# A change to a kernel

A Trainium2 kernel in raw Bass for eight cores. Each change is traced through the code before it is run; then its result is given, and at the end why.

## The inputs

From the reference program:

~~~python
D_MODEL = 1024
BATCH = 8
SEQ = 2048
DEPTH = 1
DA_HEADS = 4
DA_HEAD_DIM = 64
DA_V_DIM = 2 * DA_HEAD_DIM
RET_HEADS = 4
RET_QK_DIM = 64
RET_V_DIM = 128
RET_CHUNK = 128
Q_BLOCK = 128
D_FF = 2816
ROPE_THETA = 10000.0
EPS = 1e-6
N_MOD = 9
DA_QK_W = DA_HEADS * 2 * DA_HEAD_DIM
DA_V_W = DA_HEADS * DA_V_DIM
RET_QK_W = RET_HEADS * RET_QK_DIM
RET_V_W = RET_HEADS * RET_V_DIM
IN_SPLITS = (DA_QK_W, DA_QK_W, DA_V_W, RET_QK_W, RET_QK_W, RET_V_W, RET_V_W, D_MODEL, D_MODEL)
IN_WIDTH = 2 * DA_QK_W + DA_V_W + 2 * RET_QK_W + 2 * RET_V_W + 2 * D_MODEL
def setup_inputs(seed: int = 0) -> dict:
    key = jax.random.key(seed)
    ks = jax.random.split(key, 32)
    f32 = jnp.float32
    L = DEPTH
    D = D_MODEL
    def nrm(k, shape, scale):
        return jax.random.normal(k, shape, f32) * scale
    def gain(k, shape):
        return 1.0 + 0.05 * jax.random.normal(k, shape, f32)
    base_logit = jnp.log(2.0 ** (5.0 + jnp.arange(RET_HEADS, dtype=f32)) - 1.0)
    offset = jax.random.randint(ks[2], (BATCH, 1), 0, 1024, dtype=jnp.int32)
    positions = jnp.arange(SEQ, dtype=jnp.int32)[None, :] + offset
    return {
        'x': nrm(ks[0], (BATCH, SEQ, D), 1.0),
        'c': nrm(ks[1], (BATCH, D), 1.0),
        'positions': positions,
        'w_ada': nrm(ks[3], (L, D, N_MOD * D), D ** -0.5),
        'b_ada': nrm(ks[4], (L, N_MOD * D), 0.02),
        'norm_ffn1': gain(ks[5], (L, D)),
        'ffn1_w1': nrm(ks[6], (L, D, D_FF), D ** -0.5),
        'ffn1_w3': nrm(ks[7], (L, D, D_FF), D ** -0.5),
        'ffn1_w2': nrm(ks[8], (L, D_FF, D), D_FF ** -0.5),
        'norm_mix': gain(ks[9], (L, D)),
        'w_in': nrm(ks[10], (L, D, IN_WIDTH), D ** -0.5),
        'b_merge': nrm(ks[11], (L, 2, D), 0.02),
        'da_q_gain': gain(ks[12], (L, DA_HEAD_DIM)),
        'da_k_gain': gain(ks[13], (L, DA_HEAD_DIM)),
        'da_lambda_q1': nrm(ks[14], (L, DA_HEAD_DIM), 0.1),
        'da_lambda_k1': nrm(ks[15], (L, DA_HEAD_DIM), 0.1),
        'da_lambda_q2': nrm(ks[16], (L, DA_HEAD_DIM), 0.1),
        'da_lambda_k2': nrm(ks[17], (L, DA_HEAD_DIM), 0.1),
        'da_subln': gain(ks[18], (L, DA_V_DIM)),
        'ret_decay_f': base_logit[None] + nrm(ks[19], (L, RET_HEADS), 0.1),
        'ret_decay_b': base_logit[None] + nrm(ks[20], (L, RET_HEADS), 0.1),
        'ret_norm': gain(ks[21], (L, RET_V_DIM)),
        'w_branch_a': nrm(ks[22], (L, DA_V_W, D), DA_V_W ** -0.5),
        'w_branch_r': nrm(ks[23], (L, RET_V_W, D), RET_V_W ** -0.5),
        'w_out': nrm(ks[24], (L, D, D), D ** -0.5),
        'norm_ffn2': gain(ks[25], (L, D)),
        'ffn2_w1': nrm(ks[26], (L, D, D_FF), D ** -0.5),
        'ffn2_w3': nrm(ks[27], (L, D, D_FF), D ** -0.5),
        'ffn2_w2': nrm(ks[28], (L, D_FF, D), D_FF ** -0.5),
    }
~~~

## The kernel

This version passes the check below. Parts that the changes do not touch are left out, as marked.

~~~python
import math
import numpy as np
import concourse.bass as bass
import concourse.mybir as mybir
from concourse.bass_utils import run_bass_kernel_spmd
F32 = mybir.dt.float32
BF16 = mybir.dt.bfloat16
I32 = mybir.dt.int32
AF = mybir.ActivationFunctionType
ALU = mybir.AluOpType
AX = mybir.AxisListType
D = 1024
S = 2048
NB = 8
DFF = 2816
NCH = D // 128
NFC = DFF // 128
NT = S // 128
EPS = 1e-6
INW = 5120
LAM_INIT = 0.8 - 0.6 * math.exp(-0.3 * 0)
PI_LO = 3.1415925
TWO_PI = 2.0 * math.pi
CW1 = 6.28125
CW2 = TWO_PI - 6.28125
DSIZE = {F32: 4, BF16: 2, I32: 4}
class Sig:
    def __init__(self, nc, name, table):
        self.sem = nc.alloc_semaphore(name)
        self.n = 0
        self.now = {}
        self.known = table.get(name)
    def up(self, key=None, by=1):
        self.n += by
        self.now[key] = self.n
        return by
    def at(self, key):
        return 1 if self.known is None else self.known[key]
def write_program(nc, table):
    sigs = {}
    def sig(name):
        sigs[name] = Sig(nc, name, table)
        return sigs[name]
    def din(name, shape, dt=F32):
        return nc.dram_tensor(name, list(shape), dt, kind="ExternalInput").ap()
    x_d = din("xT", [D, S])
    out_d = nc.dram_tensor("outT", [D, S], F32, kind="ExternalOutput").ap()
# ... lines 48 to 67 left out
    arena = nc.alloc_sbuf_tensor('arena', [128, 207 * 256], F32)
    pp = [nc.alloc_psum_tensor('pp%d' % i, [128, 1024], F32) for i in range(4)]
    def view(off, dtype, shape, parts=128):
        n = math.prod(shape)
        es = DSIZE[dtype]
        assert off % 4 == 0 and off + n * es <= 207 * 1024, (off, shape)
        ap = arena.bitcast(dtype)[0:parts, off // es: off // es + n]
        if len(shape) == 2:
            ap = ap.rearrange("p (a b) -> p a b", a=shape[0])
        elif len(shape) == 3:
            ap = ap.rearrange("p (a b c) -> p a b c", a=shape[0], b=shape[1])
        elif len(shape) == 4:
            ap = ap.rearrange("p (a b c d) -> p a b c d", a=shape[0], b=shape[1], c=shape[2])
        return ap
    def ps(i, a=0, b=512):
        return pp[i // 2][:, (i % 2) * 512 + a:(i % 2) * 512 + b]
    def ps_bf4(i):
        base = (i % 2) * 1024
        return pp[i // 2].bitcast(BF16)[:, base:base + 512]
    def chunk(n):
        return slice(n * 128, (n + 1) * 128)
    K = 1024
    OFF_CONST = 64 * K
    OFF_FREE = 70 * K
    XT = view(0, F32, [NCH, S])
    at = [OFF_CONST]
    def const(dtype, shape):
        v = view(at[0], dtype, shape)
        at[0] += math.prod(shape) * DSIZE[dtype]
        return v
    ONESF = const(F32, [128]); IDB = const(BF16, [128])
    MOD = const(F32, [72]); BADA = const(F32, [72]); GAINS = const(F32, [24])
    CT = const(F32, [NCH]); SC = const(F32, [NCH])
    NA = const(F32, [24]); HG = const(F32, [24]); EPSC = const(F32, [1])
    BLKF = const(F32, [128]); RMB = const(BF16, [128]); INV = const(F32, [2]); SGN = const(F32, [1])
    GQK = const(F32, [2]); GSUB = const(F32, [1]); GRC = const(F32, [1]); DEC = const(F32, [12])
    BM = const(F32, [16]); LGN = const(F32, [12]); LG = const(F32, [12])
    ET = const(F32, [128]); DG = const(F32, [128]); XE = const(F32, [2, 128]); JV = const(F32, [2])
    GAM = const(F32, [4]); ZET = const(F32, [8])
    NLAM = const(F32, [1]); LTMP = const(F32, [8])
    assert at[0] <= OFF_FREE
    ADP = [view(OFF_FREE + 16 * K + i * 4 * K, F32, [1024]) for i in range(11)]
    ADP += [view(OFF_FREE + 84 * K + i * 4 * K, F32, [1024]) for i in range(5)]
    ACCA = [view(OFF_FREE + 122 * K + i * 4 * K, F32, [1024]) for i in range(2)]
    ADS = [view(OFF_FREE + 126 * K + i * 4 * K, F32, [1024]) for i in range(2)]
    HTG = view(OFF_FREE, BF16, [NCH, 1024])
    GT = view(OFF_FREE + 16 * K, BF16, [NFC, 1024])
# ... lines 115 to 117 left out
    O_SCR = OFF_FREE + 106 * K
    SL = [view(O_SCR + i * 2 * K, F32, [512]) for i in range(2)]
    FSQ = [view(O_SCR + 4 * K + i * 2 * K, F32, [512]) for i in range(2)]
    FRS = [view(O_SCR + 8 * K + i * 2 * K, F32, [512]) for i in range(2)]
    FTM = [view(O_SCR + 12 * K + i * 2 * K, F32, [512]) for i in range(2)]
    O_RT = OFF_FREE + 32 * K
    O_RQ = OFF_FREE + 48 * K
    O_OA = O_RQ + 25088
    O_Y = O_OA + 16 * K
    O_W = O_Y + 16 * K
    O_SC = O_W + 12 * K
    HT = view(OFF_FREE, BF16, [NCH, S])
    OAT = view(O_OA, BF16, [4, S])
    YT = view(O_Y, BF16, [4, S])
    WS = [view(O_W + i * 4 * K, BF16, [NCH, 256]) for i in range(3)]
    LQK = view(O_RQ, F32, [256]); PRD = view(O_RQ + K, F32, [128])
    POSI = view(O_RQ, I32, [S]); POSF = view(O_RQ + 8 * K, F32, [S])
    KI = view(O_RQ + 16 * K, I32, [S]); WM = view(O_RQ + 16 * K, F32, [S])
    COS = view(O_RT, F32, [S]); SIN = view(O_RT + 8 * K, F32, [S])
# ... lines 137 to 140 left out
    QT = view(O_Y, BF16, [2, S])
# ... lines 142 to 146 left out
    KT = view(O_RQ + 8 * K, BF16, [2, S])
    VA = view(O_RQ + 16 * K, BF16, [NT, 2, 130])
    PT = view(O_RQ, BF16, [3, 2, 512])
    ACS = view(O_SC, F32, [8, 129])
    T1e = view(O_SC + 5 * K, F32, [4, 128]); Oe = view(O_SC + 7 * K, F32, [4, 128]); ONe = view(O_SC + 9 * K, BF16, [4, 128])
    RC = view(O_SC + 10 * K, F32, [4, 2]); RL = view(O_SC + 10 * K + 32, F32, [4]); RSE = view(O_SC + 10 * K + 64, F32, [4])
    RQT = view(O_Y, BF16, [2, S]); RKT = view(O_Y + 8 * K, BF16, [2, S])
    VR = view(O_RQ, BF16, [NT, 512]); SG = view(O_SC, BF16, [NT, 512]); RB = view(O_RT, BF16, [NT, 4, 128])
    MK = view(O_RQ + 16 * K, F32, [2, 2, 128]); XI = view(O_RQ + 18 * K, F32, [2, 2, 128])
    ST = [view(O_RQ + (20 + 2 * i) * K, F32, [4, 128]) for i in range(2)]
    JR = view(O_RQ + 20 * K, F32, [4, 128]); YG = view(O_RQ + 22 * K, BF16, [2, 4, 128])
    SSR = view(O_RQ + 24 * K, F32, [2, 4]); RSR = view(O_RQ + 24 * K + 64, F32, [2, 4])
    O_PQ = O_SC + 16 * K
    KZ = view(O_PQ, BF16, [2, 8, 64]); PR = view(O_PQ, BF16, [2, 2, 256])
    QX = [view(O_W + (6 + 2 * i) * K, BF16, [2, 2, 2, 128]) for i in range(2)]
    MG = view(O_RT, BF16, [NCH, S])
    MWA = [view(O_W + i * 6 * K, BF16, [NCH, 128]) for i in range(2)]
    MWR = [view(O_W + i * 6 * K + 2 * K, BF16, [NCH, 128]) for i in range(2)]
    MBA = [view(O_W + i * 6 * K + 4 * K, BF16, [4, 128]) for i in range(2)]
    MBR = [view(O_W + i * 6 * K + 5 * K, BF16, [4, 128]) for i in range(2)]
    SA = [view(O_SC + i * 2 * K, F32, [512]) for i in range(2)]
    SR = [view(O_SC + 4 * K + i * 2 * K, F32, [512]) for i in range(2)]
    M1 = [view(O_SC + 8 * K + i * 2 * K, F32, [512]) for i in range(2)]
    M2 = [view(O_SC + 12 * K + i * 2 * K, F32, [512]) for i in range(2)]
    WO = [view(O_W + i * 4 * K, BF16, [NCH, 256]) for i in range(2)]
    class Scr:
        def __init__(self, off, ntok):
            self.SQ = view(off, F32, [ntok])
            self.RS = view(off + 4 * ntok, F32, [ntok])
            self.TM = [view(off + 8 * ntok + i * 4 * ntok, F32, [ntok]) for i in range(2)]
    m_scr = Scr(O_SC, 512)
    CON, CONB, CON2 = sig('const_loaded'), sig('constb_loaded'), sig('const2_loaded')
    WAL = [[sig('wada_loaded%d_%d' % (g, k)) for k in range(NCH)] for g in range(2)]
    WSTL = [sig('wada_staged%d' % i) for i in range(2)]
    XL = [[sig('x_loaded%d_%d' % (h, c)) for c in range(NCH)] for h in range(2)]
    W13L = [sig('w13_loaded%d' % i) for i in range(3)]
    W2L = [sig('w2_loaded%d' % i) for i in range(2)]
    LQL, POL = sig('lqk_loaded'), sig('pos_loaded')
    WSL = [sig('win_loaded%d' % i) for i in range(3)]
    MWL = [sig('mw_loaded%d' % i) for i in range(2)]
    WOL = [sig('wout_loaded%d' % i) for i in range(2)]
    OST = sig('out_stored')
    SIC, ADA, EPC, MODS = sig('silu_c'), sig('ada_mm'), sig('eps_set'), sig('mod_step')
    ADV = sig('ada_scaled')
    FAD = sig('ffn_norm_add')
    NSQ, NSS = sig('norm_square'), sig('norm_sum')
    NAD = sig('norm_add_mix')
    NLN, NRS, NMU, HTD = sig('norm_ln'), sig('norm_rs'), sig('norm_mult'), sig('norm_ht')
    UPA, UPB, SIL, GLU, DWN, RES = (sig('up_a'), sig('up_b'), sig('silu'), sig('glu'), sig('down'), sig('residual'))
    LAMD, LAMA, ROD, ROA = sig('lam_dve'), sig('lam_act'), sig('rope_dve'), sig('rope_act')
    ZMM, ZSQ, ZSS, ZLN, ZRS, ZQN, ZCP = (sig('z_mm'), sig('z_square'), sig('z_sum'), sig('z_ln'), sig('z_rs'),
# ... lines 198 to 200 left out
    MSD = sig('qz_va_set')
    VMM, VCA, VCD, GCA = sig('v_mm'), sig('v_copied_act'), sig('v_copied_dve'), sig('gate_silu')
    SMM, EXP, PVM = sig('score_mm'), sig('exp'), sig('pv_mm')
    ACD, EPD, EPA = sig('acc_copied'), sig('epi_dve'), sig('epi_act')
    OTP, OCD = sig('o_transposed'), sig('o_copied')
    RSD, RSA = sig('ret_setup_dve'), sig('ret_setup_act')
    RTK, RKZ, RKV, RSC, RRB = (sig('ret_kt'), sig('ret_kz'), sig('ret_kv'), sig('ret_state'), sig('ret_state_bf'))
    RSM, RMK, RQX, RPV = sig('ret_score'), sig('ret_masked'), sig('ret_qx'), sig('ret_pv')
    RQZ = sig('ret_qx_zero')
    RSQ, RRD, RLN, RRS = sig('ret_square'), sig('ret_reduce'), sig('ret_ln'), sig('ret_rs')
    RYG, RTR, RYT = sig('ret_gated'), sig('ret_transposed'), sig('ret_done')
    MGA, MGB, MGC, MGD = sig('mg_a'), sig('mg_b'), sig('mg_ga'), sig('mg_gr')
    MSA, MSR, MM1, MM2, MMG = sig('mg_sa'), sig('mg_sr'), sig('mg_m1'), sig('mg_m2'), sig('merged')
    WOM = sig('wout_mm')
    def block_of(w_d, i, shape):
        return w_d[i * 128:(i + 1) * 128, :].rearrange("p (c n) -> p c n", c=shape)
    def win_block(c0, w):
        return win_d[c0 * D:(c0 + w) * D].rearrange("(p c n) -> p c n", p=128, c=NCH)
    x_v = x_d.rearrange("(c p) s -> p c s", p=128)
    o_v = out_d.rearrange("(c p) s -> p c s", p=128)
    w1_d, w3_d, w2_d = (f1w1_d, f2w1_d), (f1w3_d, f2w3_d), (f1w2_d, f2w2_d)
    def tok(g):
        return slice(g * 512, (g + 1) * 512)
    def sp_prologue(sp):
# ... lines 225 to 237 left out
    def sp_ada(sp):
        for i in range(2 * NCH, 9 * NCH):
            g, k = i // NCH, i % NCH
            if i >= 2 * NCH + 2:
                sp.wait_ge(ADV.sem, ADV.at(((i - 2) // NCH, (i - 2) % NCH)))
            elif i == 2 * NCH:
                sp.wait_ge(ADA.sem, ADA.at(1))
            sp.dma_start(out=ADS[i % 2], in_=wada_d[i * 128:(i + 1) * 128, :]).then_inc(
                WSTL[i % 2].sem, WSTL[i % 2].up((g, k), 16))
    def act_x_loads(act):
        for c in range(NCH):
            act.dma_start(out=XT[:, c, 0:1024], in_=x_v[:, c, 0:1024]).then_inc(XL[0][c].sem, XL[0][c].up('in', 16))
    def pool_prologue(pool):
        pool.dma_start(out=IDB, in_=ident_d).then_inc(CONB.sem, CONB.up('all', 16))
        pool.dma_start(out=RMB, in_=rmat_d).then_inc(CONB.sem, CONB.up('all', 16))
    def act_prologue(act):
        act.wait_ge(CON.sem, CON.at('all'))
        act.activation(out=SC, in_=CT, func=AF.Silu).then_inc(SIC.sem, SIC.up('silu'))
# ... lines 256 to 275 left out
    def ada_ps(g):
        return ps(5, 0, 8) if g == 1 else ps(7, 0, 8)
    def pe_ada(pe, g):
        pe.wait_ge(ADV.sem, ADV.at((g, NCH - 1)))
        acc = ACCA[g] if g < 2 else ACCA[0]
        for j in range(8):
            mm = pe.matmul(ada_ps(g)[:, j:j + 1], lhsT=acc[:, j * 128:(j + 1) * 128], rhs=ONESF[:, 0:1],
                           start=True, stop=True)
        mm.then_inc(ADA.sem, ADA.up(g))
# ... lines 285 to 301 left out
    ADA_PLACES = ([(0, 'u', i) for i in range(1, 2 * NFC, 2)] + [(0, 'd', i) for i in range(2 * NCH) if i % 5 != 4]
                  + [(1, 'u', i) for i in range(0, 2 * NFC - 2, 2)])
    assert len(ADA_PLACES) == 7 * NCH
    ADA_TERM = {place: (2 + i // NCH, i % NCH) for i, place in enumerate(ADA_PLACES)}
    ADA_SUM = {(tg, kind, i + 2): g for (tg, kind, i), (g, k) in ADA_TERM.items() if k == NCH - 1}
    def dve_ada(dve, place):
        if place in ADA_SUM:
            dve_mod(dve, ADA_SUM[place])
        if place in ADA_TERM:
            dve_ada_term(dve, *ADA_TERM[place])
# ... lines 312 to 326 left out
    def act_norm_scale(act, u, n, dst):
        for c in range(NCH):
            act.wait_ge(NMU.sem, NMU.at((u, c)))
            act.activation(out=dst(c), in_=u_tm(u, c), func=AF.Identity, scale=NA[:, n * 8 + c:n * 8 + c + 1],
                           bias=MOD[:, 3 * n * 8 + c:3 * n * 8 + c + 1]).then_inc(HTD.sem, HTD.up((u, c)))
    def u_tm(u, c):
        return m_scr.TM[c % 2]
    def add_squares(eng, u, scr):
        for c in range(1, NCH):
            eng.wait_ge(NSQ.sem, NSQ.at((u, c)))
            if c >= 2:
                eng.wait_ge(NAD.sem, NAD.at((u, c - 1)))
            eng.tensor_tensor(out=scr.SQ, in0=scr.SQ, in1=scr.TM[c % 2], op=ALU.add).then_inc(
                NAD.sem, NAD.up((u, c)))
    def pe_norm(pe, u, ng, scr):
        pe.wait_ge(NAD.sem, NAD.at((u, NCH - 1)))
        for i in range(ng):
            pe.matmul(ps(6 + i % 2), lhsT=ONESF, rhs=scr.SQ[:, i * 512:(i + 1) * 512], start=True,
                      stop=True).then_inc(NSS.sem, NSS.up((u, i)))
    def dve_norm_mult(dve, u, g0, ng, scr):
        dve.wait_ge(NRS.sem, NRS.at((u, ng - 1)))
        for c in range(NCH):
            if c >= 2:
                dve.wait_ge(HTD.sem, HTD.at((u, c - 2)))
            dve.tensor_tensor(out=scr.TM[c % 2], in0=XT[:, c, g0 * 512:(g0 + ng) * 512], in1=scr.RS,
                              op=ALU.mult).then_inc(NMU.sem, NMU.up((u, c)))
    def x_ready(eng, n, g, c):
        if n == 0:
            eng.wait_ge(XL[g // 2][c].sem, XL[g // 2][c].at('in'))
        else:
            eng.wait_ge(RES.sem, RES.at((1, c, g)))
    def act_square(act, n, g, c):
        x_ready(act, n, g, c)
        if c:
            if c >= 3:
                act.wait_ge(FAD.sem, FAD.at((n, g, c - 2)))
            elif g % 2:
                act.wait_ge(FAD.sem, FAD.at((n, g - 1, NCH - 1)))
        dst = FSQ[g % 2] if c == 0 else FTM[c % 2]
        act.activation(out=dst, in_=XT[:, c, tok(g)], func=AF.Square).then_inc(NSQ.sem, NSQ.up(((n, g), c)))
    def dve_square_add(dve, n, g, c):
        dve.wait_ge(NSQ.sem, NSQ.at(((n, g), c)))
        if c >= 2:
            dve.wait_ge(FAD.sem, FAD.at((n, g, c - 1)))
        dve.tensor_tensor(out=FSQ[g % 2], in0=FSQ[g % 2], in1=FTM[c % 2], op=ALU.add).then_inc(
            FAD.sem, FAD.up((n, g, c)))
    def pe_square_sum(pe, n, g):
        pe.wait_ge(FAD.sem, FAD.at((n, g, NCH - 1)))
        if g % 2:
            pe.wait_ge(NLN.sem, NLN.at(((n, g - 1), 0)))
        pe.matmul(ps(6), lhsT=ONESF, rhs=FSQ[g % 2], start=True, stop=True).then_inc(NSS.sem, NSS.up(((n, g), 0)))
    def act_rs(act, n, g):
        act.wait_ge(NSS.sem, NSS.at(((n, g), 0)))
        if g >= 2:
            act.wait_ge(NMU.sem, NMU.at(((n, g - 2), NCH - 1)))
        act.activation(out=FRS[g % 2], in_=ps(6), func=AF.Ln, scale=1.0 / D, bias=EPSC).then_inc(
            NLN.sem, NLN.up(((n, g), 0)))
        act.wait_ge(NLN.sem, NLN.at(((n, g), 0)))
        act.activation(out=FRS[g % 2], in_=FRS[g % 2], func=AF.Exp, scale=-0.5).then_inc(
            NRS.sem, NRS.up(((n, g), 0)))
    def dve_normed(dve, n, g, c):
        i = (g % 2) * NCH + c
        if c == 0:
            dve.wait_ge(NRS.sem, NRS.at(((n, g), 0)))
            dve.wait_ge(FAD.sem, FAD.at((n, g | 1, NCH - 1)))
        if i >= 2:
            pg, pc = (g, c - 2) if c >= 2 else (g - 1, NCH - 2 + c)
            dve.wait_ge(HTD.sem, HTD.at(((n, pg), pc)))
        dve.tensor_tensor(out=FTM[c % 2], in0=XT[:, c, tok(g)], in1=FRS[g % 2], op=ALU.mult).then_inc(
            NMU.sem, NMU.up(((n, g), c)))
    def act_modulate(act, n, g, c):
        act.wait_ge(NMU.sem, NMU.at(((n, g), c)))
        act.activation(out=HTG[:, c, (g % 2) * 512:(g % 2 + 1) * 512], in_=FTM[c % 2], func=AF.Identity,
                       scale=NA[:, n * 8 + c:n * 8 + c + 1],
                       bias=MOD[:, 3 * n * 8 + c:3 * n * 8 + c + 1]).then_inc(HTD.sem, HTD.up(((n, g), c)))
    def pool_ffn(pool, n):
        i = n // 2
        for tg in range(2):
            for j in range(11):
                sl = j % 3
                if j >= 3:
                    pool.wait_ge(UPB.sem, UPB.at((n, tg, (j - 3) * 2 + 1, 1)))
                elif tg:
                    pool.wait_ge(UPB.sem, UPB.at((n, 0, (9 + sl if sl < 2 else 8) * 2 + 1, 1)))
                elif n:
                    pool.wait_ge(RES.sem, RES.at((1, NCH - 1, 3)))
                elif j == 1:
                    pool.wait_ge(WAL[1][4].sem, WAL[1][4].at('in'))
                for dst, src in ((W1s[sl], w1_d[i]), (W3s[sl], w3_d[i])):
                    pool.dma_start(out=dst, in_=block_of(src, j, NCH)).then_inc(
                        W13L[sl].sem, W13L[sl].up((n, tg, j), 16))
            for j in range(4):
                sl = j % 2
                if j >= 2:
                    pool.wait_ge(DWN.sem, DWN.at((n, tg, (j - 2) * 2 + 1, 1)))
                elif tg:
                    pool.wait_ge(DWN.sem, DWN.at((n, 0, (j + 2) * 2 + 1, 1)))
                elif n == 0:
                    pool.wait_ge(ADV.sem, ADV.at((1, NCH - 1)))
                for a, b in ((0, 6), (6, 11), (11, 17), (17, 22)):
                    pool.dma_start(out=W2s[sl][:, a:b, :], in_=block_of(w2_d[i], j, NFC)[:, a:b, :]).then_inc(
                        W2L[sl].sem, W2L[sl].up((n, tg, j), 16))
    def pe_ffn(pe, n):
# ... lines 430 to 436 left out
        for tg in range(2):
            for m in range(2 * NFC):
# ... lines 439 to 444 left out
                if m >= 2:
                    pe.wait_ge(GLU.sem, GLU.at((n, tg, f - 1, half)))
                elif tg:
                    pe.wait_ge(GLU.sem, GLU.at((n, 0, NFC - 1, half)))
                for k in range(NCH):
# ... lines 450 to 479 left out
    def act_ffn(act, n):
# ... lines 481 to 493 left out
        for tg in range(2):
            for m in range(2 * NFC):
                f, half, q = m // 2, m % 2, m % 2
                act.wait_ge(UPA.sem, UPA.at((n, tg, f, half)))
                if m >= 2:
                    act.wait_ge(GLU.sem, GLU.at((n, tg, f - 1, half)))
                elif tg:
                    act.wait_ge(GLU.sem, GLU.at((n, 0, NFC - 1, half)))
                act.activation(out=SL[q], in_=ps(2 * q), func=AF.Silu).then_inc(SIL.sem, SIL.up((n, tg, f, half)))
# ... lines 503 to 510 left out
    def dve_ffn(dve, n):
# ... lines 512 to 523 left out
        for tg in range(2):
# ... lines 525 to 537 left out
            for d in range(NCH):
                for half in range(2):
                    g = tg * 2 + half
                    dve.wait_ge(DWN.sem, DWN.at((n, tg, d, half)))
                    dve.scalar_tensor_tensor(out=XT[:, d, tok(g)], in0=ps(4 + half),
                                             scalar=HG[:, n * 8 + d:n * 8 + d + 1], in1=XT[:, d, tok(g)],
                                             op0=ALU.mult, op1=ALU.add).then_inc(RES.sem, RES.up((n, d, g)))
                    if n == 0:
# ... lines 546 to 551 left out
    def act_mixer_norm(act):
        for g in range(4):
            def x_ready(eng, c, g=g):
                eng.wait_ge(RES.sem, RES.at((0, c, g)))
# ... lines 556 to 561 left out
            if g == 0:
                act.wait_ge(DWN.sem, DWN.at((0, 1, NCH - 1, 1)))
                act.wait_ge(MODS.sem, MODS.at(('na', 1)))
            act_norm_scale(act, (1, g), 1, lambda c, g=g: HT[:, c, tok(g)])
    def pool_mixer_norm(pool):
        for g in range(4):
            add_squares(pool, (1, g), m_scr)
    def pe_mixer_norm(pe):
        for g in range(4):
            if g == 0:
                pe.wait_ge(NLN.sem, NLN.at(((0, 3), 0)))
            pe_norm(pe, (1, g), 1, m_scr)
    def dve_mixer_norm(dve):
        for g in range(4):
            dve_norm_mult(dve, (1, g), g, 1, m_scr)
    def sp_lam(sp):
        sp.wait_ge(DWN.sem, DWN.at((0, 1, NCH - 1, 1)))
        sp.dma_start(out=LQK, in_=lqk_d).then_inc(LQL.sem, LQL.up('all', 16))
# ... lines 580 to 600 left out
    def act_lam(act):
        act.wait_ge(CON2.sem, CON2.at('all'))
        act.wait_ge(LAMD.sem, LAMD.at('sum'))
        act.activation(out=LTMP[:, 2:4], in_=LTMP[:, 0:2], func=AF.Exp).then_inc(LAMA.sem, LAMA.up('exp'))
        act.activation(out=LGN, in_=DEC, func=AF.Exp, scale=-1.0).then_inc(LAMA.sem, LAMA.up('elgn'))
        act.wait_ge(LAMA.sem, LAMA.at('elgn'))
        act.activation(out=LGN, in_=LGN, func=AF.Ln, bias=1.0).then_inc(LAMA.sem, LAMA.up('lgn'))
    def sp_tables(sp, br):
        if br == 0:
            sp.wait_ge(LAMD.sem, LAMD.at('sum'))
        else:
            sp.wait_ge(PVM.sem, PVM.at((1, 1, 3, NT - 1)))
        sp.dma_start(out=POSI, in_=pos_d).then_inc(POL.sem, POL.up(br, 16))
    def dve_tables(dve, br):
        def step(ins, key):
            ins.then_inc(ROD.sem, ROD.up((br, key)))
            dve.wait_ge(ROD.sem, ROD.at((br, key)))
# ... lines 618 to 634 left out
    def act_tables(act, br):
        act.wait_ge(ROD.sem, ROD.at((br, 'sx')))
        act.activation(out=SIN, in_=SIN, func=AF.Sin, scale=SGN[:, 0:1]).then_inc(ROA.sem, ROA.up((br, 'sin')))
        act.wait_ge(ROD.sem, ROD.at((br, 'cx')))
        act.activation(out=COS, in_=COS, func=AF.Sin).then_inc(ROA.sem, ROA.up((br, 'cos')))
    LOADS = [('q', 0), ('k', 0), ('v', 0), ('q', 1), ('k', 1), ('v', 1),
             ('rq', 0), ('rk', 0), ('rq', 1), ('rk', 1), ('rv', 0), ('rv', 1), ('rg', 0), ('rg', 1)]
    COL = {'q': (0, 256), 'k': (512, 256), 'v': (1024, 256), 'rq': (1536, 128), 'rk': (1792, 128),
           'rv': (2048, 256), 'rg': (2560, 256)}
    SLOT = {load: i % 3 for i, load in enumerate(LOADS)}
    CHUNKS = {load: (2 if load[0] in 'qk' else 1) for load in LOADS if load[0][-1] in 'qk'}
    def last_mm(load):
        if load in CHUNKS:
            return ZMM, (load, CHUNKS[load] - 1, 3)
        return VMM, (load, NT - 1)
    def pool_win(pool, load):
        i = LOADS.index(load)
        sl = SLOT[load]
        c0, w = COL[load[0]]
        c0 += load[1] * w
        if i >= 3:
            mm, key = last_mm(LOADS[i - 3])
            pool.wait_ge(mm.sem, mm.at(key))
        elif i == 0:
            pool.wait_ge(DWN.sem, DWN.at((0, 1, NCH - 1, 1)))
        pool.dma_start(out=WS[sl][:, :, 0:w], in_=win_block(c0, w)).then_inc(WSL[sl].sem, WSL[sl].up(load, 16))
    def pair_units(pr):
        return [(load, hl, g) for load in (('q', pr), ('k', pr)) for hl in range(2) for g in range(4)]
    ZBANK = (0, 1, 6)
    def pe_qk_product(pe, us, pr, i):
        load, hl, g = us[i]
        sl = SLOT[load]
# ... lines 667 to 670 left out
        if i >= 3:
            pe.wait_ge(ZQN.sem, ZQN.at(us[i - 3]))
        elif pr:
            pe.wait_ge(OCD.sem, OCD.at((0, 1, 3)))
        for k in range(NCH):
            mm = pe.matmul(ps(ZBANK[i % 3]), lhsT=WS[sl][:, k, hl * 128:(hl + 1) * 128], rhs=HT[:, k, tok(g)],
                           start=(k == 0), stop=(k == NCH - 1))
        mm.then_inc(ZMM.sem, ZMM.up(us[i]))
# ... lines 679 to 712 left out
    def dve_qk(dve, pr):
# ... lines 714 to 716 left out
        for i in range(len(us) + 1):
# ... lines 718 to 722 left out
            if i >= 1:
                u, b = us[i - 1], (i - 1) % 2
                load, hl, g = u
                dve.wait_ge(ZRO.sem, ZRO.at(u))
                dve.tensor_tensor(out=ZDb[b], in0=ps(4 + b), in1=SIN[:, tok(g)], op=ALU.mult).then_inc(
                    ZT2.sem, ZT2.up(u))
                dve.wait_ge(ZT1P.sem, ZT1P.at(u))
                dve.wait_ge(ZT2.sem, ZT2.at(u))
                dst = QT if load[0] == 'q' else KT
                dve.tensor_tensor(out=dst[:, hl, tok(g)], in0=ZCb[b], in1=ZDb[b], op=ALU.add).then_inc(
                    ZQK.sem, ZQK.up(u))
    def pool_qk(pool, pr, load):
        for i, u in enumerate(pair_units(pr)):
            if u[0][0] == load:
                if pr == 0 and i == 0:
                    pool.wait_ge(ROA.sem, ROA.at((0, 'cos')))
                pool.wait_ge(ZQN.sem, ZQN.at(u))
                pool.tensor_tensor(out=ZCb[i % 2], in0=ZNb[:, i % 2, :], in1=COS[:, tok(u[2])], op=ALU.mult).then_inc(
                    ZT1P.sem, ZT1P.up(u))
    RET_UNITS = [((z, pr), 0, g) for pr in range(2) for z in ('rq', 'rk') for g in range(4)]
    def pe_rqk(pe):
        us = RET_UNITS
        for i in range(len(us) + 1):
            if i < len(us):
# ... lines 747 to 752 left out
                for k in range(NCH):
                    mm = pe.matmul(ps(i % 3), lhsT=WS[sl][:, k, 0:128], rhs=HT[:, k, tok(g)], start=(k == 0),
                                   stop=(k == NCH - 1))
                mm.then_inc(ZMM.sem, ZMM.up(us[i]))
# ... lines 757 to 762 left out
    def act_rqk(act):
        us = RET_UNITS
        for i, u in enumerate(us):
            act.wait_ge(ZMM.sem, ZMM.at(u))
            if i >= 2:
                act.wait_ge(ZQK.sem, ZQK.at(us[i - 2]))
            act.copy(out=ZNb[:, i % 2, :], in_=ps(i % 3)).then_inc(ZCP.sem, ZCP.up(u))
    def pool_rqk(pool):
        pool.wait_ge(ROA.sem, ROA.at((1, 'cos')))
        for i, u in enumerate(RET_UNITS):
            pool.wait_ge(ZCP.sem, ZCP.at(u))
            pool.tensor_tensor(out=ZCb[i % 2], in0=ZNb[:, i % 2, :], in1=COS[:, tok(u[2])], op=ALU.mult).then_inc(
                ZT1P.sem, ZT1P.up(u))
            if u[2] == 3:
                pool_win(pool, LOADS[LOADS.index(u[0]) + 3])
    def dve_rqk(dve):
        dve.wait_ge(ROA.sem, ROA.at((1, 'cos')))
        for i, u in enumerate(RET_UNITS):
            load, _, g = u
            dve.wait_ge(ZRO.sem, ZRO.at(u))
            dve.tensor_tensor(out=ZDb[i % 2], in0=ps(3 + i % 2), in1=SIN[:, tok(g)], op=ALU.mult).then_inc(
                ZT2.sem, ZT2.up(u))
            dve.wait_ge(ZT1P.sem, ZT1P.at(u))
            dve.wait_ge(ZT2.sem, ZT2.at(u))
            dst = RQT if load[0] == 'rq' else RKT
            dve.tensor_tensor(out=dst[:, load[1], tok(g)], in0=ZCb[i % 2], in1=ZDb[i % 2], op=ALU.add).then_inc(
                ZQK.sem, ZQK.up(u))
    def pe_tokens(pe, load):
        sl = SLOT[load]
        pe.wait_ge(WSL[sl].sem, WSL[sl].at(load))
        for tt in range(NT):
            b = tt % 2
            if tt >= 2:
                cp = GCA if load[0] == 'rg' else (VCA if b == 0 else VCD)
                pe.wait_ge(cp.sem, cp.at((load, tt - 2)))
            elif load == ('rg', 1):
                pe.wait_ge(GCA.sem, GCA.at((('rg', 0), NT - 2 + b)))
            elif load == ('rg', 0) or load == ('rv', 1):
                cp = VCA if b == 0 else VCD
                pe.wait_ge(cp.sem, cp.at((('rv', 1 if load[0] == 'rg' else 0), NT - 2 + b)))
            elif load != ('v', 0):
                pe.wait_ge(OCD.sem, OCD.at((0 if load == ('v', 1) else 1, 1, 3)))
            for k in range(NCH):
                mm = pe.matmul(ps(6 + b, 0, 256), lhsT=HT[:, k, tt * 128:(tt + 1) * 128], rhs=WS[sl][:, k, 0:256],
                               start=(k == 0), stop=(k == NCH - 1))
            mm.then_inc(VMM.sem, VMM.up((load, tt)))
    def act_tokens(act, load):
        if load[0] == 'rg':
            act.wait_ge(ZQK.sem, ZQK.at(RET_UNITS[-1]))
            for tt in range(NT):
                act.wait_ge(VMM.sem, VMM.at((load, tt)))
                act.activation(out=SG[:, tt, load[1] * 256:(load[1] + 1) * 256], in_=ps(6 + tt % 2, 0, 256),
                               func=AF.Silu).then_inc(
                    GCA.sem, GCA.up((load, tt)))
            return
        for tt in range(0, NT, 2):
            act.wait_ge(VMM.sem, VMM.at((load, tt)))
            act.copy(out=v_dst(load, tt), in_=v_src(load, 0)).then_inc(VCA.sem, VCA.up((load, tt)))
    def dve_tokens(dve, load):
        for tt in range(1, NT, 2):
            dve.wait_ge(VMM.sem, VMM.at((load, tt)))
            dve.tensor_copy(out=v_dst(load, tt), in_=v_src(load, 1)).then_inc(VCD.sem, VCD.up((load, tt)))
    def v_dst(load, tt):
        return VA[:, tt, :, 0:128] if load[0] == 'v' else VR[:, tt, load[1] * 256:(load[1] + 1) * 256]
    def v_src(load, b):
        src = ps(6 + b, 0, 256)
        return src.rearrange("p (h d) -> p h d", h=2) if load[0] == 'v' else src
    DA_STEPS = [(hl, qg, kt) for hl in range(2) for qg in range(4) for kt in range(NT)]
    DA_RS, DA_OUT = 9, 11
    def pe_da_scores(pe, pr, i):
        hl, qg, kt = DA_STEPS[i]
        if i >= 2:
            pe.wait_ge(EXP.sem, EXP.at((pr,) + DA_STEPS[i - 2]))
        elif i == 0:
            pe.wait_ge(ZQK.sem, ZQK.at((('k', pr), 1, 3)))
        for m in range(2):
            rows = slice(m * 64, (m + 1) * 64)
            mm = pe.matmul(ps(2 * (i % 2) + m), lhsT=KT[rows, hl, chunk(kt)], rhs=QT[rows, hl, tok(qg)],
                           start=True, stop=True)
        mm.then_inc(SMM.sem, SMM.up((pr, hl, qg, kt)))
# ... lines 843 to 857 left out
    def pe_da_out(pe, pr, hl, qg):
        pe.wait_ge(EPD.sem, EPD.at((pr, hl, qg, 'out')))
        for qt in range(4):
            tr = pe.transpose(ps_bf4(7)[:, chunk(qt)], ONe[:, qt, :], IDB)
        tr.then_inc(OTP.sem, OTP.up((pr, hl, qg)))
    def pe_da(pe, pr):
        n = len(DA_STEPS)
        pe_da_scores(pe, pr, 0)
        pe_da_scores(pe, pr, 1)
        for i in range(n):
            if i + 2 < n:
                pe_da_scores(pe, pr, i + 2)
            pe_da_pv(pe, pr, i)
            if i >= NT and i % NT == DA_OUT:
                pe_da_out(pe, pr, *DA_STEPS[i - NT][:2])
        pe_da_out(pe, pr, 1, 3)
    def act_da_rs(act, pr, hl, qg):
        u = (pr, hl, qg)
        act.wait_ge(EPD.sem, EPD.at(u + ('ss',)))
        act.activation(out=RSE, in_=RSE, func=AF.Ln, scale=1.0 / 128, bias=EPSC).then_inc(EPA.sem, EPA.up(u + ('ln',)))
        act.wait_ge(EPA.sem, EPA.at(u + ('ln',)))
        act.activation(out=RSE, in_=RSE, func=AF.Exp, scale=-0.5).then_inc(EPA.sem, EPA.up(u + ('rs',)))
    def act_da(act, pr):
        for i, (hl, qg, kt) in enumerate(DA_STEPS):
            if i >= NT and kt == DA_RS:
                act_da_rs(act, pr, *DA_STEPS[i - NT][:2])
            act.wait_ge(SMM.sem, SMM.at((pr, hl, qg, kt)))
            if i >= 3:
                act.wait_ge(PVM.sem, PVM.at((pr,) + DA_STEPS[i - 3]))
            act.activation(out=PT[:, i % 3, :, :], in_=pp[i % 2].rearrange("p (m c) -> p m c", m=2), func=AF.Exp,
                           scale=0.125).then_inc(EXP.sem, EXP.up((pr, hl, qg, kt)))
        act_da_rs(act, pr, 1, 3)
    def dve_da(dve, pr):
        for hl in range(2):
            for qg in range(4):
                u = (pr, hl, qg)
                def step(ins, key):
                    ins.then_inc(EPD.sem, EPD.up(u + (key,)))
                    dve.wait_ge(EPD.sem, EPD.at(u + (key,)))
# ... lines 897 to 916 left out
                dve.wait_ge(OTP.sem, OTP.at(u))
                dve.tensor_scalar(out=OAT[:, pr * 2 + hl, tok(qg)], in0=ps_bf4(7), scalar1=GSUB[:, 0:1], scalar2=None,
                                  op0=ALU.mult).then_inc(OCD.sem, OCD.up(u))
    def dve_da_ones(dve, pr):
        dve.memset(VA[:, :, :, 128:130], 1.0).then_inc(MSD.sem, MSD.up(('va', pr)))
# ... lines 922 to 937 left out
    def act_ret_setup(act):
        act.wait_ge(RSD.sem, RSD.at('fb'))
        act.activation(out=MK4, in_=MK4, func=AF.Exp).then_inc(RSA.sem, RSA.up('mask'))
        for pr in range(2):
            for di in range(2):
                act.activation(out=XI[:, pr, di, :], in_=XE[:, di, :], func=AF.Exp,
                               scale=LG[:, 8 + di * 2 + pr:9 + di * 2 + pr]).then_inc(RSA.sem, RSA.up('xi'))
        act.activation(out=GAM, in_=LG[:, 8:12], func=AF.Exp, scale=128.0).then_inc(RSA.sem, RSA.up('gam'))
        act.wait_ge(RSD.sem, RSD.at('zet'))
        act.activation(out=ZET, in_=ZET, func=AF.Exp).then_inc(RSA.sem, RSA.up('zet'))
    NSL = NT - 1
    def pe_rt_kt(pe, sl):
        if sl == 0:
            pe.wait_ge(ZQK.sem, ZQK.at(RET_UNITS[-1]))
        if sl >= 2:
            pe.wait_ge(RKZ.sem, RKZ.at(sl - 2))
        for i, n in enumerate((sl, NT - 1 - sl)):
            for pr in range(2):
                c = (i * 2 + pr) * 128
                tr = pe.transpose(ps_bf4(sl % 2)[:, c:c + 128], RKT[:, pr, chunk(n)], IDB)
        tr.then_inc(RTK.sem, RTK.up(sl))
# ... lines 959 to 973 left out
    def dve_rt_kz(dve, sl):
        dve.wait_ge(RTK.sem, RTK.at(sl))
        if sl == 0:
            dve.wait_ge(RSA.sem, RSA.at('zet'))
        if sl >= 2:
            dve.wait_ge(RKV.sem, RKV.at(sl - 2))
        dve.tensor_tensor(out=KZ[:, sl % 2, :, :], in0=ps_bf4(sl % 2).rearrange("p (a b) -> p a b", a=8),
                          in1=ZET.unsqueeze(2).to_broadcast([128, 8, 64]), op=ALU.mult).then_inc(RKZ.sem, RKZ.up(sl))
# ... lines 982 to 994 left out
    def act_rt_state(act, sl):
        act.wait_ge(RSC.sem, RSC.at(sl))
        st = ST[(sl + 1) % 2]
        act.activation(out=RB[:, sl + 1, 0:2, :], in_=st[:, 0:2, :], func=AF.Copy, scale=0.125).then_inc(
            RRB.sem, RRB.up((sl, 'f')))
        act.activation(out=RB[:, NSL - 1 - sl, 2:4, :], in_=st[:, 2:4, :], func=AF.Copy, scale=0.125).then_inc(
            RRB.sem, RRB.up(sl))
    def pe_rt_scores(pe, n):
        if n >= 2:
            pe.wait_ge(RMK.sem, RMK.at(n - 2))
        elif n == 1:
            pe.wait_ge(RSC.sem, RSC.at(NSL - 1))
        for h in range(4):
            pr, rows = h // 2, slice((h % 2) * 64, (h % 2 + 1) * 64)
            mm = pe.matmul(ps(2 * (n % 2) + h % 2, pr * 128, (pr + 1) * 128), lhsT=RKT[rows, pr, chunk(n)],
                           rhs=RQT[rows, pr, chunk(n)], start=True, stop=True)
        mm.then_inc(RSM.sem, RSM.up(n))
    def rt_y(n):
        return 4 + n % 3
# ... lines 1014 to 1032 left out
    def pe_rt_out(pe, n):
        pe.wait_ge(RYG.sem, RYG.at(n))
        if n == 0:
            pe.wait_ge(GCA.sem, GCA.at((('rg', 1), NT - 1)))
        if n >= 1:
            pe.wait_ge(RYT.sem, RYT.at(n - 1))
        for h in range(4):
            tr = pe.transpose(ps_bf4(7)[:, h * 128:(h + 1) * 128], YG[:, n % 2, h, :], IDB)
        tr.then_inc(RTR.sem, RTR.up(n))
    def pe_rt(pe):
        pe_rt_kt(pe, 0)
        for sl in range(NSL):
# ... lines 1045 to 1063 left out
            if n >= 2:
                pool.wait_ge(RPV.sem, RPV.at(n - 2))
            for hh in range(2):
                rows = slice(hh * 64, (hh + 1) * 64)
                qx = pool.tensor_tensor(out=QX[n % 2][rows, hh, :, :, :],
                                        in0=RQT[rows, :, chunk(n)].unsqueeze(2).to_broadcast([64, 2, 2, 128]),
                                        in1=XI[rows, :, :, :], op=ALU.mult)
            qx.then_inc(RQX.sem, RQX.up(n))
    def act_rt(act):
        for sl in range(NSL):
            act_rt_state(act, sl)
        for i in range(1, NT + 4):
            if i <= NT:
                n = i - 1
                act.wait_ge(RPV.sem, RPV.at(n))
                if n >= 1:
                    act.wait_ge(RRD.sem, RRD.at(n - 1))
                act.activation(out=JR, in_=ps(rt_y(n)).rearrange("p (a b) -> p a b", a=4), func=AF.Square).then_inc(
                    RSQ.sem, RSQ.up(n))
            if 2 <= i <= NT + 1:
                n = i - 2
                act.wait_ge(RRD.sem, RRD.at(n))
                act.activation(out=RSR[:, n % 2, :], in_=SSR[:, n % 2, :], func=AF.Ln, scale=1.0 / 128,
                               bias=EPSC).then_inc(RLN.sem, RLN.up(n))
                act.wait_ge(RLN.sem, RLN.at(n))
                act.activation(out=RSR[:, n % 2, :], in_=RSR[:, n % 2, :], func=AF.Exp, scale=-0.5).then_inc(
                    RRS.sem, RRS.up(n))
            if i >= 4:
                n = i - 4
                act.wait_ge(RTR.sem, RTR.at(n))
                act.activation(out=YT[:, :, chunk(n)], in_=ps_bf4(7).rearrange("p (a b) -> p a b", a=4),
                               func=AF.Copy, scale=GRC[:, 0:1]).then_inc(RYT.sem, RYT.up(n))
    def dve_rt(dve):
        dve_rt_kz(dve, 0)
        for sl in range(NSL):
            if sl + 1 < NSL:
                dve_rt_kz(dve, sl + 1)
            dve_rt_scan(dve, sl)
        for i in range(NT + 3):
            if i < NT:
                dve.wait_ge(RSM.sem, RSM.at(i))
                if i == 0:
                    dve.wait_ge(RSD.sem, RSD.at('mask'))
                if i >= 2:
                    dve.wait_ge(RPV.sem, RPV.at(i - 2))
                dve.tensor_tensor(out=PR[:, i % 2, :, :], in0=pp[i % 2].rearrange("p (a b) -> p a b", a=2)[:, :, 0:256],
                                  in1=MK.rearrange("p a b c -> p a (b c)"), op=ALU.mult).then_inc(RMK.sem, RMK.up(i))
            if 2 <= i <= NT + 1:
                n = i - 2
                dve.wait_ge(RSQ.sem, RSQ.at(n))
                dve.tensor_reduce(out=SSR[:, n % 2, :], in_=JR, axis=AX.X, op=ALU.add).then_inc(RRD.sem, RRD.up(n))
            if i >= 3:
                n = i - 3
                dve.wait_ge(RRS.sem, RRS.at(n))
                if n >= 2:
                    dve.wait_ge(RTR.sem, RTR.at(n - 2))
                for h in range(4):
                    yg = dve.scalar_tensor_tensor(out=YG[:, n % 2, h, :], in0=ps(rt_y(n), h * 128, (h + 1) * 128),
                                                  scalar=RSR[:, n % 2, h:h + 1], in1=SG[:, n, h * 128:(h + 1) * 128],
                                                  op0=ALU.mult, op1=ALU.mult)
                yg.then_inc(RYG.sem, RYG.up(n))
    def pool_merge(pool, d):
        sl = d % 2
        if d >= 2:
            pool.wait_ge(MGD.sem, MGD.at((d - 2, 3)))
        elif d == 1:
            pool.wait_ge(RPV.sem, RPV.at(NT - 1))
        for dst, src in ((MWA[sl], win_block(3072 + d * 128, 128)), (MWR[sl], win_block(4096 + d * 128, 128)),
                         (MBA[sl], block_of(wba_d, d, 4)), (MBR[sl], block_of(wbr_d, d, 4))):
            pool.dma_start(out=dst, in_=src).then_inc(MWL[sl].sem, MWL[sl].up(d, 16))
    def pool_wout(pool):
        for j in range(4):
            sl = j % 2
            if j < 2:
                pool.wait_ge(MGD.sem, MGD.at((6 + j, 3) if j == 0 else (NCH - 1, 3)))
            else:
                pool.wait_ge(WOM.sem, WOM.at(((j - 2) * 2 + 1, 3)))
            pool.dma_start(out=WO[sl], in_=block_of(wout_d, j, NCH)).then_inc(WOL[sl].sem, WOL[sl].up(j, 16))
    def merge_before(d, tq):
        i = d * 4 + tq - 2
        return (i // 4, i % 4) if i >= 0 else None
    def pe_merge(pe):
        for d in range(NCH):
            sl = d % 2
            pe.wait_ge(MWL[sl].sem, MWL[sl].at(d))
            for tq in range(4):
                b = tq % 2
                was = merge_before(d, tq)
                if was:
                    pe.wait_ge(MM1.sem, MM1.at(was))
                    pe.wait_ge(MM2.sem, MM2.at(was))
                elif b == 1:
                    pass
                if d == 0 and tq == 0:
                    pe.wait_ge(OCD.sem, OCD.at((1, 1, 3)))
                    pe.wait_ge(RYT.sem, RYT.at(NT - 1))
                for c in range(4):
                    mm = pe.matmul(ps(b * 4), lhsT=MBA[sl][:, c, :], rhs=OAT[:, c, tok(tq)], start=(c == 0),
                                   stop=(c == 3))
                mm.then_inc(MGA.sem, MGA.up((d, tq)))
                for c in range(4):
                    mm = pe.matmul(ps(b * 4 + 1), lhsT=MBR[sl][:, c, :], rhs=YT[:, c, tok(tq)], start=(c == 0),
                                   stop=(c == 3))
                mm.then_inc(MGB.sem, MGB.up((d, tq)))
                for k in range(NCH):
                    mm = pe.matmul(ps(b * 4 + 2), lhsT=MWA[sl][:, k, :], rhs=HT[:, k, tok(tq)], start=(k == 0),
                                   stop=(k == NCH - 1))
                mm.then_inc(MGC.sem, MGC.up((d, tq)))
                for k in range(NCH):
                    mm = pe.matmul(ps(b * 4 + 3), lhsT=MWR[sl][:, k, :], rhs=HT[:, k, tok(tq)], start=(k == 0),
                                   stop=(k == NCH - 1))
                mm.then_inc(MGD.sem, MGD.up((d, tq)))
        pe.wait_ge(MMG.sem, MMG.at((NCH - 1, 1)))
        for d in range(NCH):
            j, dl = d // 2, d % 2
            if dl == 0:
                pe.wait_ge(WOL[j % 2].sem, WOL[j % 2].at(j))
            for tq in range(4):
                if d == 0 and tq < 2:
                    pe.wait_ge(MMG.sem, MMG.at((NCH - 1, 2 + tq)))
                else:
                    i = d * 4 + tq - 2
                    pe.wait_ge(RES.sem, RES.at((1, i // 4, i % 4)))
                for k in range(NCH):
                    mm = pe.matmul(ps(tq % 2), lhsT=WO[j % 2][:, k, dl * 128:(dl + 1) * 128], rhs=MG[:, k, tok(tq)],
                                   start=(k == 0), stop=(k == NCH - 1))
                mm.then_inc(WOM.sem, WOM.up((d, tq)))
    def act_merge(act):
        for d in range(NCH):
            for tq in range(4):
                b = tq % 2
                was = merge_before(d, tq)
                act.wait_ge(MGC.sem, MGC.at((d, tq)))
                if was:
                    act.wait_ge(MM2.sem, MM2.at(was))
                act.activation(out=SA[b], in_=ps(b * 4 + 2), func=AF.Sigmoid, bias=BM[:, d:d + 1]).then_inc(
                    MSA.sem, MSA.up((d, tq)))
                act.wait_ge(MGD.sem, MGD.at((d, tq)))
                act.activation(out=SR[b], in_=ps(b * 4 + 3), func=AF.Sigmoid, bias=BM[:, 8 + d:9 + d]).then_inc(
                    MSR.sem, MSR.up((d, tq)))
    def dve_merge(dve):
        for d in range(NCH):
            for tq in range(4):
                b = tq % 2
                was = merge_before(d, tq)
                dve.wait_ge(MGA.sem, MGA.at((d, tq)))
                dve.wait_ge(MSA.sem, MSA.at((d, tq)))
                dve.tensor_tensor(out=M1[b], in0=ps(b * 4), in1=SA[b], op=ALU.mult).then_inc(
                    MM1.sem, MM1.up((d, tq)))
                dve.wait_ge(MGB.sem, MGB.at((d, tq)))
                dve.wait_ge(MSR.sem, MSR.at((d, tq)))
                dve.tensor_tensor(out=M2[b], in0=ps(b * 4 + 1), in1=SR[b], op=ALU.mult).then_inc(
                    MM2.sem, MM2.up((d, tq)))
                dve.wait_ge(MM2.sem, MM2.at((d, tq)))
                dve.tensor_tensor(out=MG[:, d, tok(tq)], in0=M1[b], in1=M2[b], op=ALU.add).then_inc(
                    MMG.sem, MMG.up((d, tq)))
        dve.wait_ge(MODS.sem, MODS.at(('hg', 1)))
        for d in range(NCH):
            for tq in range(4):
                dve.wait_ge(WOM.sem, WOM.at((d, tq)))
                dve.scalar_tensor_tensor(out=XT[:, d, tok(tq)], in0=ps(tq % 2), scalar=HG[:, 8 + d:9 + d],
                                         in1=XT[:, d, tok(tq)], op0=ALU.mult, op1=ALU.add).then_inc(
                    RES.sem, RES.up((1, d, tq)))
    def sp_out(sp):
        for tg in range(2):
            for d in range(NCH):
                sp.wait_ge(RES.sem, RES.at((2, d, tg * 2 + 1)))
                sp.dma_start(out=o_v[:, d, tg * 1024:(tg + 1) * 1024],
                             in_=XT[:, d, tg * 1024:(tg + 1) * 1024]).then_inc(OST.sem, OST.up((tg, d), 16))
        sp.wait_ge(OST.sem, OST.at((1, NCH - 1)))
    with nc.Block() as block:
        @block.tensor
        def _(pe):
            pe_ffn(pe, 0)
            pe_mixer_norm(pe)
            for pr in range(2):
# ... lines 1240 to 1313 left out
        def _(sp):
            sp_prologue(sp)
            sp_ada(sp)
            sp_lam(sp)
            sp_tables(sp, 0)
            sp_tables(sp, 1)
            sp_out(sp)
    return {name: s.now for name, s in sigs.items()}
def build_program():
    table = write_program(bass.Bass("TRN2", target_bir_lowering=False), {})
    nc = bass.Bass("TRN2", target_bir_lowering=False)
    write_program(nc, table)
    return nc
_CACHE = {}
def _consts():
    return {
# ... lines 1330 to 1337 left out
        "xe": np.tile(np.concatenate([np.arange(1, 129), np.arange(128, 0, -1)])[None, :], (128, 1)).astype(np.float32),
        "jv": np.stack([127 - np.arange(128), np.arange(128)], axis=1).astype(np.float32),
    }
def _rmat():
    r = np.zeros((128, 128), dtype=np.float32)
    for m in range(128):
        src = (m // 64) * 64 + ((m % 64) + 32) % 64
        r[src, m] = 1.0
    return r
def _inv():
    j = (np.arange(128) % 32).astype(np.float32)
    inv0 = (1.0 / (np.float32(10000.0) ** (np.arange(0, 64, 2, dtype=np.float32) / np.float32(64)))).astype(np.float32)
    inv1 = (1.0 / (np.float32(10000.0) ** np.linspace(0.0, 1.0, 32, dtype=np.float32))).astype(np.float32)
    idx = np.arange(128) % 32
    return np.stack([inv0[idx], inv1[idx]], axis=1).astype(np.float32)
def _etab():
    c = np.arange(128, dtype=np.float32)
    return (c[None, :] - c[:, None]).astype(np.float32)
def kernel(**inp):
# ... lines 1357 to 1360 left out
    A = lambda a: np.ascontiguousarray(a)
# ... lines 1362 to 1364 left out
    def blocks(w, cols):
        k, n = w.shape
        return A(w.reshape(k // 128, 128, n // cols, cols).transpose(2, 1, 0, 3))
# ... lines 1368 to 1387 left out
    shared["gqk"] = A(np.stack([np.tile(inp['da_q_gain'][0], 2), np.tile(inp['da_k_gain'][0], 2)], axis=1).astype(f32))
# ... lines 1389 to 1409 left out
~~~

## The check

Each version is built for the chip and then run in the instruction-level simulator with its race detector on. The run must end, and the outputs must be finite and agree with the reference within bounds. A version can fail by a data race, a semaphore race, a deadlock, NaN or inf, wrong values, a read of memory that it has not written, or a refusal by the build. The simulator fills memory that was never written with NaN and refuses most reads of bytes that still belong to an earlier tile.

## Change 1, to the kernel above

~~~diff
--- before.py
+++ after.py
@@ -1152,8 +1152,14 @@
                 if was:
                     pe.wait_ge(MM1.sem, MM1.at(was))
                     pe.wait_ge(MM2.sem, MM2.at(was))
-                elif b == 1:
-                    pass
+                for k in range(NCH):
+                    mm = pe.matmul(ps(b * 4 + 2), lhsT=MWA[sl][:, k, :], rhs=HT[:, k, tok(tq)], start=(k == 0),
+                                   stop=(k == NCH - 1))
+                mm.then_inc(MGC.sem, MGC.up((d, tq)))
+                for k in range(NCH):
+                    mm = pe.matmul(ps(b * 4 + 3), lhsT=MWR[sl][:, k, :], rhs=HT[:, k, tok(tq)], start=(k == 0),
+                                   stop=(k == NCH - 1))
+                mm.then_inc(MGD.sem, MGD.up((d, tq)))
                 if d == 0 and tq == 0:
                     pe.wait_ge(OCD.sem, OCD.at((1, 1, 3)))
                     pe.wait_ge(RYT.sem, RYT.at(NT - 1))
@@ -1165,14 +1171,6 @@
                     mm = pe.matmul(ps(b * 4 + 1), lhsT=MBR[sl][:, c, :], rhs=YT[:, c, tok(tq)], start=(c == 0),
                                    stop=(c == 3))
                 mm.then_inc(MGB.sem, MGB.up((d, tq)))
-                for k in range(NCH):
-                    mm = pe.matmul(ps(b * 4 + 2), lhsT=MWA[sl][:, k, :], rhs=HT[:, k, tok(tq)], start=(k == 0),
-                                   stop=(k == NCH - 1))
-                mm.then_inc(MGC.sem, MGC.up((d, tq)))
-                for k in range(NCH):
-                    mm = pe.matmul(ps(b * 4 + 3), lhsT=MWR[sl][:, k, :], rhs=HT[:, k, tok(tq)], start=(k == 0),
-                                   stop=(k == NCH - 1))
-                mm.then_inc(MGD.sem, MGD.up((d, tq)))
         pe.wait_ge(MMG.sem, MMG.at((NCH - 1, 1)))
         for d in range(NCH):
             j, dl = d // 2, d % 2
~~~

### Trace

1. Diff by hunk.
   - Hunk 1, `pe_merge`: drops `elif b == 1: pass`. It inserts the two gate groups (`MWA[sl]`, `MWR[sl]` with `HT`, banks `b*4+2` and `b*4+3`, increments of MGC and MGD) ahead of the `OCD`/`RYT` waits and the two branch groups.
   - Hunk 2: removes the same two gate groups from after the MGB increment. Shapes, counts and slots stay the same.

2. New PE order per unit (d, tq): waits on MM1/MM2 of `was`; gate A into bank b*4+2, MGC; gate R into bank b*4+3, MGD; at (0,0) the waits on OCD and RYT; branch A into bank b*4, MGA; branch R into bank b*4+1, MGB. The removed `elif` held only `pass`, so no wait went with it.

3. Does (0,0) now write banks 2 and 3 too early? Retention scores use `ps(2 * (n % 2) + h % 2)`, so n=15 used banks 2 and 3, read by DVE as `pp[1]` for RMK(15). `pe_rt_out(pe, 15)` waits `RYG.at(15)`, which comes through RRS, RLN, RRD and RSQ from RPV(15); it is also a later DVE operation than the mask. The bodies of `pe_rt_pv` and `pe_rt` are partly unseen, but RYT(15) needs RTR(15), so PE issued that output transpose within the retention phase. These banks have been read by then.

4. Unit (0,1), `was` None: gates write banks 6 and 7. Bank 7 is read by ACT for RYT(15), and PE has met `RYT.at(NT - 1)` in unit (0,0). Bank 6 held y for n=14, covered by RYG(15). Both are ordered.

5. A middle unit, (3,2): `was` is (3,0). MM2(3,0) waits MSR(3,0), and MM1(3,0) waits MSA(3,0), so ACT has read banks 2 and 3 and DVE banks 0 and 1. The moved groups stand after these waits, so reuse of banks is closed.

6. Could ACT start SA[0] before SG is dead? SA[0] is at O_SC, inside the 16 KiB SG. ACT waits RTR(15) in `act_rt`, and that transpose follows PE's wait on RYG(15), the last SG reader. Closed. MG overlays RB and VR, but the DVE product still waits MGA, which still follows RYT(15).

7. Cycle check: MGC and MGD need only weights, HT and the `was` products. The sigmoids need MGC and MGD; the products need the branch matmuls and sigmoids. No wait points backwards within a unit. MGC, MGD, MGA and MGB each keep one increment per unit, so the table's values 1 to 32 still name the same units.

8. Who else waits on MGD? `pool_merge` has `pool.wait_ge(MGD.sem, MGD.at((d - 2, 3)))`, then loads `MWA[sl]`, `MWR[sl]`, `MBA[sl]` and `MBR[sl]`. Before the change, MGD was the last matmul of the unit, and TensorE matmuls complete in program order, as the Trainium skill's TensorE page states, so it covered all four weight tiles.
   For d=2 Pool waits MGD((0,3)) = 4, sl=0. Now value 4 arrives before unit (0,3) runs its eight branch matmuls: four with `lhsT=MBA[0][:, c, :]` and four with `lhsT=MBR[0][:, c, :]`. Pool may then write MBA[0] (O_W+4K to +5K) and MBR[0] (+5K to +6K) while PE still has to read them.

9. Does anything else order these? DMA descriptors follow only Pool's wait; the printed `pool_merge` has no wait on MGA or MGB. The calls for d≥2 are in the left-out block body, but the function's only guard for d≥2 is that MGD line. PE reaches its MBA reads without any wait after MGD((0,3)), so the two run unordered. The same happens for d=3 to 7, at values 8 up to 24.
   DMA start-up latency may let the reads win on timing, so the values could come out right; timing is not an order.

10. `pool_wout`: j=0 waits MGD((6,3)) and writes O_W to +4K, which holds only MWA[0] and MWR[0], both read before MGD. j=1 waits MGD((7,3)) and writes +4K to +8K: MBA[0], MBR[0] (last read in d=6, earlier in PE order) and MWA[1] (read before MGD). Both remain ordered, as MBA[1] and MBR[1] lie at +10K to +12K.

11. Weighing: the banks, scratch and waits of the moved groups close. The moved MGD increment no longer marks the end of the MBA/MBR reads, while `pool_merge` still relies on it. The first meeting is the load for d=2 against the branch matmuls of (0,3), an unordered write and read of SBUF on every schedule. The forecast is a data race; wrong values would only follow if the loads won.

Verdict before the run: it fails with a data race (chance of passing: 4 in 100).

### Result

The version failed with a data race.

~~~text
RaceCondition: Single-core race (core 0)
WRITE(arena) without proper synchronization with prior op READ(arena) which is PE instruction #6629, but this WRITE is only synchronized with PE instructions through #6628. The current op is SDMA packets on SWDGE queue 0 (qPoolDynamic) engines 0,1,2,3,4,5,6,7,8,9,10,11,12,13,14,15 (#102 on engine 0).
Prior Instruction I-7874 :  PE Matmult out=[dt.float32@pp2_set:[[1024, 128], [1, 512]]] in=[dt.bfloat16@arena_set+74496:[[105984, 128], [1, 512]], dt.bfloat16@arena_set+91392:[[105984, 128], [1, 128]]] start_tensor_calc=True stop_tensor_calc=False tile_size=(128, 128) tile_position=(0, 0) 
Current Instruction I-16950 :  PL DMACopy out=[dt.bfloat16@arena_set+91392:[[105984, 128], [1, 512]]] in=[dt.float32@w_ba_set+131072:[[512, 128], [1, 512]]] queue=qPoolDynamic mode=Copy oob_is_err=True cce_op=AluOpType.bypass single_packet=False ant_dge_precooked=False  update:S[mw_loaded0]+=16
~~~

## Trying a fix

Steps 8 and 9 found this race. Offset 91392 in both instructions is MBA[0]; 74496 is OAT at c=0, tq=3, pp2 is bank 4, and source offset 131072 is block d=2. Pool must wait for MGB, now each unit's last increment, covering #6629 and the MBR reads.

~~~diff
--- before.py
+++ after.py
@@ -1126,5 +1126,5 @@
         sl = d % 2
         if d >= 2:
-            pool.wait_ge(MGD.sem, MGD.at((d - 2, 3)))
+            pool.wait_ge(MGB.sem, MGB.at((d - 2, 3)))
         elif d == 1:
             pool.wait_ge(RPV.sem, RPV.at(NT - 1))
~~~

MGB((d - 2, 3)) comes from the last matmul on a slot, so it covers all four weight tiles before the next load. MGB has the same 32 counts, and PE reaches it without needing load d, so no cycle forms. pool_wout may keep MGD: j=0 and j=1 overwrite only tiles read by then. The remaining risk is a fault hidden behind this one, perhaps in the earlier gate writes to banks 2 and 3, but the printed waits order those. Chance of passing: 95 in 100.

The patched version passed the check.

The run confirms the one-line patch and that `pool_wout` needs no change in the simulator; the patched version was not run on a chip. The patch cures the fault and keeps the moved gate groups. From d=2 on, each load again follows the last matmul that reads its slot, and no other printed place needs mending. The forecast's "the printed waits order those" rests partly on the left-out body of `pe_rt`, which calls `pe_rt_out`.

## Why change 1 failed

A count vouches for the matmul that carries it and for those before it in program order, as the Trainium skill's TensorE page gives it, and for nothing issued later. Before the change MGD sat on each unit's last matmul, so Pool's wait in `pool_merge` also covered the branch reads.

On a chip nothing orders the DMA after those reads either, so weights could be overwritten before use; whether timing would expose it is not run.

The trace in hindsight. The forecast before the first run was right. Steps 8 and 9 decided it, and both hold.

Step 10's claim that `pool_wout` stayed ordered agrees with the code, and the patched version, which leaves those waits on MGD, passed. Step 3 leaned on the partly unseen `pe_rt_pv` and `pe_rt`, and step 9 on unseen call sites. The patched version keeps the moved gate groups, so their early bank writes also satisfied the checker.

To carry over. When matmul groups that carry separate semaphores are reordered on TensorE, find every wait that used the formerly last group's count as the end of the whole unit, and check which reads and writes now come after that count.
